# A change to a kernel

A Trainium2 kernel in raw Bass. Each change is traced through the code before it is run; then its result is given, and at the end why.

## The inputs

From the reference program:

~~~python
D_MODEL = 1024
BATCH = 1
SEQ = 256
DEPTH = 4
N_MIXERS = 3
BLOCK = 128
ROPE_THETA = 10000.0
NORM_EPS = 1e-6
A_HEADS = 8
A_HEAD_DIM = D_MODEL // (2 * A_HEADS)
A_V_DIM = 2 * A_HEAD_DIM
A_IN = 4 * A_HEADS * A_HEAD_DIM + A_HEADS * A_V_DIM
B_HEADS = 16
B_HEAD_DIM = D_MODEL // B_HEADS
B_IN = 3 * B_HEADS * B_HEAD_DIM
C_HEADS = 16
C_KV_HEADS = 2
C_GROUP = C_HEADS // C_KV_HEADS
C_HEAD_DIM = 64
WINDOW = 128
C_IN = (C_HEADS + 2 * C_KV_HEADS) * C_HEAD_DIM
ROPE_DIM = 64
FFN_HIDDEN = -(-8 * D_MODEL // (3 * 256)) * 256
N_A = (DEPTH + 2) // 3
N_B = (DEPTH + 1) // 3
N_C = DEPTH // 3
DEPTH_2 = 1
PLE_DIM = 256
HEAD_DIM = 64
ATTN_WIDTH = D_MODEL // 2
ATTN_HEADS = ATTN_WIDTH // HEAD_DIM
SSM_WIDTH = D_MODEL - ATTN_WIDTH
SSM_GROUP = 16
SSM_GROUPS = SSM_WIDTH // SSM_GROUP
SSM_STATE = 64
MIX_WIDTH = ATTN_WIDTH + SSM_WIDTH
IN_WIDTH = 4 * ATTN_WIDTH + 2 * SSM_WIDTH
DILATED_CONFIGS = ((128, 1), (512, 4), (2048, 16))
BLOCK_Q = 128
EPS = 1e-6
DT_MIN = 1e-3
def setup_inputs(seed=0):
    out = dict(first_inputs(seed))
    for name, value in second_inputs(seed + 1).items():
        if name != "x":
            out[name + "_2"] = value
    return out
def setup_inputs(seed=0):
    import zlib
    import numpy as np
    out = dict(_drawn_inputs(seed))
    spreads = {}
    factors = {'c_sinks': 3.933,
     'mix_norm_2': 8.0,
     'q_norm_2': 8.0,
     'k_norm_2': 8.0,
     'lambda_re_2': 64.0,
     'lambda_im_2': 64.0,
     'log_dt_2': 64.0,
     'b_re_2': 64.0,
     'b_im_2': 64.0,
     'c_re_2': 64.0,
     'c_im_2': 64.0,
     'w_glu_2': 4.431,
     'b_glu_2': 64.0,
     'ple_norm_2': 64.0,
     'p_2': 2.914,
     'w_ple_gate_2': 4.347,
     'w_ple_proj_2': 2.92}
    for name, (base, spread) in spreads.items():
        noise = np.random.default_rng([zlib.crc32(name.encode()), seed]).standard_normal(out[name].shape)
        drawn = base * np.exp(spread * noise) if base else spread * noise
        out[name] = __import__('jax').numpy.asarray(drawn.astype(out[name].dtype))
    for name, factor in factors.items():
        out[name] = (out[name] * factor).astype(out[name].dtype)
    return out
~~~

## The kernel

This version passes the check below. Parts that the changes do not touch are left out, as marked.

~~~python
import math
from contextlib import ExitStack
import numpy as np
import concourse.bass as bass
from concourse import mybir
F32 = mybir.dt.float32
F32R = mybir.dt.float32r
I32 = mybir.dt.int32
ALU = mybir.AluOpType
ACT = mybir.ActivationFunctionType
AX = mybir.AxisListType.X
P = 128
TOK = 256
M = TOK // P
D = 1024
KT = D // P
HALF = 32
HD = 64
# ... lines 19 to 22 left out
RING = 3
UNIT = 2048
DEPTH = 4
SSM_COL = 512
CH = 16
TILES = 16
# ... lines 29 to 74 left out
D_GROUPS = (("q", 0), ("k", 0), ("q", 2), ("k", 2), ("q", 4), ("q", 6), ("k", 4), ("k", 6))
# ... lines 76 to 86 left out
PROJ, OUT_A, GLU, OUT_S = L_UNITS, L_UNITS + 1, L_UNITS + 3, L_UNITS + 4
RAW_UNITS = 4
C_ACC = {(0, 0): 0, (0, 1): 7, (1, 0): 1, (1, 1): 2}
def col_units(cols):
    out = []
    for c in range(0, cols, 512):
        n = min(512, cols - c)
        kt = UNIT // n
        out.append([(c, n, k, kt) for k in range(0, KT, kt)])
    return out
def in_chunks(kind):
    if kind == "window":
        return [[(c, 256, 0, KT)] for c in (1024, 0, 256, 512, 768)]
    chunks = col_units(MIXER[kind]["cols"])
    return [chunks[c] for c in D_ORDER]
def out_chunks():
    first, second = col_units(D)
    return [[first[0], second[0]], [first[1], second[1]]]
G_ROWS = 4 * DEPTH + 2
MIX_ROW, PLE_ROW = 4 * DEPTH, 4 * DEPTH + 1
# ... lines 107 to 113 stand in the diff
        for _ in range(NCH - 1):
            out += gate_up + [(None, 0, 4)]
# ... lines 116 to 121 left out
def build(nc, a, out, layers=DEPTH):
    ctx = ExitStack()
    with ctx:
        def sb(name, shape, dt=F32):
            return ctx.enter_context(nc.sbuf_tensor(name, shape, dt))
        def sem(name):
            return ctx.enter_context(nc.semaphore(name))
# ... lines 129 to 132 left out
        tok = sb("tok", [P, M, D])
        xt_head = sb("xt_head", [P, KT, TOK], F32R)
        xt_rest = sb("xt_rest", [P, KT, TOK], F32R)
# ... lines 136 to 141 left out
        scr_v = sb("scr_v", [P, 2, 512])
# ... lines 143 to 183 left out
        gain_t = sb("gain_t", [P, KT, G_ROWS])
        rstd_post = sb("rstd_post", [P, M])
        rcp_l = sb("rcp_l", [P, 2, 4])
        PAR = 2 * TILES + 4 + 4 + 2
        s5_par_t = sb("s5_par_t", [P, PAR])
# ... lines 189 to 198 left out
        gain_rows = scr_a[0:MIX_ROW, :]
# ... lines 200 to 230 left out
        ps = ctx.enter_context(nc.psum_tensor("ps", [P, 8, 512], F32))
# ... lines 232 to 241 left out
        const_in = sem("const_in")
        ident_in = sem("ident_in")
        masks_in = sem("masks_in")
# ... lines 245 to 251 stand in the diff
        head_done = sem("head_done")
        rest_done = sem("rest_done")
        unit_used = sem("unit_used")
        evac_v = sem("evac_v")
        rope_made = sem("rope_made")
        rope_added = sem("rope_added")
# ... lines 258 to 263 left out
        gain_rows_in = sem("gain_rows_in")
        gain_turned = sem("gain_turned")
        late_rows_in = sem("late_rows_in")
        late_turned = sem("late_turned")
        late_there = sem("late_there")
# ... lines 269 to 272 left out
        xt_ready = sem("xt_ready")
        xt_head_done = sem("xt_head_done")
        xt_rest_done = sem("xt_rest_done")
# ... lines 276 to 290 left out
        trig_done = sem("trig_done")
# ... lines 292 to 346 left out
        OUT_UNITS = sum(len(c) for c in col_units(D))
        FFN_UNITS = 3 * NCH
        TOTAL = sum(units_of(k) + OUT_UNITS + FFN_UNITS for k in layer_names) + units_of("dilated") + 1 + OUT_UNITS + 1 + OUT_UNITS
# ... lines 350 to 354 left out
        FIRST_GATE = TOTAL - OUT_UNITS
# ... lines 356 to 366 left out
        def quarters(u):
            return 4 * u if u <= FIRST_RAW else 4 * (u - RAW_UNITS)
        TURNS = sum({"diff": 8, "stick": len(B_TURNS), "window": 5}[k] for k in layer_names) + 9
        GLU_AT = ((4, 0), (5, 0), (7, 0), (7, TOK))
# ... lines 371 to 376 stand in the diff
            return [tiles2(t_[:, 512 * half:512 * half + 512]) for t_ in tabs[g]]
        GATE_TURNS = ((0, 0), (1, 0), (0, 1), (1, 1))
        def raw(u):
# ... lines 380 to 385 stand in the diff
            return [(slice(n * t, n * t + n), gain_t[:, k0 + t, row:row + 1], 1 if n == 512 else t % 2) for t in range(kt)]
        def acc_bank(kind, m, c):
            return {"diff": 2 + 2 * m + c, "stick": 2 + m + 2 * c, "window": C_ACC[m, c]}[kind]
# ... lines 389 to 398 left out
        def diff_turned(i):
            what, first = D_GROUPS[i]
# ... lines 401 to 429 left out
        def cols_of(c):
            return slice(512 * c, 512 * c + 512)
# ... lines 432 to 441 left out
        @block.sync
# ... lines 443 to 450 stand in the diff
                elif u == FIRST_GATE + RING:
                    sp.wait_ge(unit_used, FIRST_GATE - RING + 1)
                elif u >= RING and raw_unit(u - RING):
                    sp.wait_ge(unit_used, u - RING + 1)
# ... lines 455 to 461 stand in the diff
                s = kmaj(w)[:, k:k + kt, c:c + n]
                load(u, 0, v[:, 0:kt // 2, :], s[:, 0:kt // 2, :], v[:, kt // 2:kt, :], s[:, kt // 2:kt, :])
            u = 0
            for li, kind in enumerate(layer_names):
                for w, chunks in ((w_in[kind][inst[li]], in_chunks(kind)), (w_out[kind][inst[li]], out_chunks())):
                    for chunk in chunks:
                        for c, n, k, kt in chunk:
# ... lines 469 to 475 stand in the diff
                gate, up, down = (kmaj(a[f"ffn_w_{n}"][li]) for n in ("gate", "up", "down"))
                def load_gu(u, more, k, col):
# ... lines 478 to 494 left out
            first, second = out_chunks()
# ... lines 496 to 501 left out
            for i, (c, m, lo, hi, _) in enumerate(LAST_PARTS):
                w = slice(512 * c + lo, 512 * c + hi)
                sp.wait_ge(x_out, i + 1)
                sp.dma_start(out[0, P * m:P * m + P, w], x[:, m, w]).then_inc(out_done, 16)
            sp.wait_ge(out_done, 16 * len(LAST_PARTS))
# ... lines 507 to 512 left out
        def _(pool):
# ... lines 514 to 550 left out
            def s5_loads():
                pool.memset(qkv[:, 0, 1536:2560], 0.0).then_inc(wide_zero, 1)
                for r_, n_ in enumerate(("re", "im")):
# ... lines 554 to 559 stand in the diff
            for r_, name in enumerate(("lambda_re_2", "lambda_im_2")):
                pool.dma_start(s5_rows[TILES * r_:TILES * r_ + TILES, :], a[name][0].rearrange("(i g) n -> i (g n)", g=2)).then_inc(late_rows_in, 16)
# ... lines 562 to 573 left out
            pool.tensor_copy(ident_r[:, :], C("ident"))
# ... lines 575 to 627 left out
        def _(act):
# ... lines 629 to 638 left out
            def head(u, more=0, between=None, some=(0, 4)):
                if isinstance(more, int) and more == 0 and u >= TOTAL:
                    return
                s = u % RING
# ... lines 643 to 650 stand in the diff
                    act.wait_ge(unit_used, u - RING + 1 + more * RING)
                for i, (w, by, count) in enumerate(quarters_of(u, some)[0]):
                    if between and i == 1:
                        between()
                    ins = act.activation(w_head[:, s, w], raw(u)[:, w], ACT.Copy, scale=1.0 if by is None else by)
                    if count:
                        ins.then_inc(head_done, count)
            def entry(by_half, split=None, norm=True, groups=range(4), there=None):
                for g in groups:
                    n["xt"] += 1
                    act.wait_ge(xt_ready, n["xt"])
                    act.activation(group(xt_head, g, by_half), group_bank(g, by_half), ACT.Copy).then_inc(xt_head_done, 1)
                    if g == 1 and split is not None:
                        head(split)
                if norm:
                    square_of_x(0, there)
                    square_of_x(1, there)
            def gate_turned(i):
                m, c = GATE_TURNS[i]
                n["xt"] += 1
                act.wait_ge(xt_ready, n["xt"])
                act.activation(group(xt_head, 2 * m + c, True), group_bank(i, True), ACT.Copy).then_inc(xt_head_done, 1)
            def square_of_x(m, there=None):
# ... lines 674 to 680 stand in the diff
                for m, c, bank, ready in some:
                    act.wait_ge(*(ready if isinstance(ready, tuple) else (bank_ready, n["bank"] + ready)))
# ... lines 683 to 700 left out
            def window(u):
                def turned(i):
                    n["turn"] += 1
                    act.wait_ge(turn_ready, n["turn"])
                    act.activation(win_turned(i), ps[:, 6, :].rearrange("p (t c) -> p t c", t=2), ACT.Copy).then_inc(turn_used, 1)
                def spread_out(t):
                    act.wait_ge(t_ready, n["pair"] + t + 1)
                    if t >= 4:
                        act.wait_ge(o_ready, n["o"] + t - 3)
                    for c in range(2):
                        last = act.activation(win_p(t)[:, 384 * c:384 * c + 384], win_s(t)[:, c, 0:384], ACT.Copy)
                    last.then_inc(t_done, 1)
# ... lines 713 to 786 left out
            def diff(u, first):
# ... lines 788 to 793 left out
                def turned(i):
                    n["turn"] += 1
                    act.wait_ge(turn_ready, n["turn"])
                    act.activation(diff_turned(i), ps[:, diff_turn_bank(i), :].rearrange("p (t c) -> p t c", t=2), ACT.Copy).then_inc(turn_used, 1)
                def spread_out(t):
                    act.wait_ge(t_ready, n["pair"] + t + 1)
                    act.activation(spread(t), ps[:, 5, 0:384], ACT.Copy).then_inc(t_done, 1)
# ... lines 801 to 815 left out
                def xt(g):
                    n["xt"] += 1
                    act.wait_ge(xt_ready, n["xt"])
                    act.activation(group(xt_head, g, False), diff_xt(g), ACT.Copy).then_inc(xt_head_done, 1)
                for s in range(12):
# ... lines 821 to 830 left out
                    if 5 <= s < 11:
# ... lines 832 to 837 stand in the diff
                        for t in range(4):
# ... lines 839 to 852 left out
            def stick(u):
# ... lines 854 to 860 left out
                def turned(i, bank):
                    n["turn"] += 1
                    act.wait_ge(turn_ready, n["turn"])
                    act.activation(diff_turned(i), ps[:, bank, :].rearrange("p (t c) -> p t c", t=2), ACT.Copy).then_inc(turn_used, 1)
# ... lines 865 to 966 left out
            def dilated(u):
# ... lines 968 to 971 left out
                def turned(dst, bank, by=1.0):
                    n["turn"] += 1
                    act.wait_ge(turn_ready, n["turn"])
                    act.activation(dst, ps[:, bank, :].rearrange("p (t c) -> p t c", t=2), ACT.Copy, scale=by).then_inc(turn_used, 1)
# ... lines 976 to 994 left out
                def spread_out(t):
                    act.wait_ge(t_ready, n["pair"] + t + 1)
                    if t:
                        act.wait_ge(o_ready, n["o"] + t)
                    for c in range(2):
                        last = act.activation(d_spread[c], ps[:, 2 + c, 0:MAP], ACT.Copy)
                    last.then_inc(t_done, 1)
# ... lines 1002 to 1051 left out
                proj_copied(1)
                turned(gs_t[:, 2:4, :], 7)
# ... lines 1054 to 1063 stand in the diff
                head(u + OUT_S)
                head(u + OUT_S + 1)
# ... lines 1066 to 1079 left out
            def rotary():
                act.wait_ge(ang_done, 1)
                act.activation(cosb[:, :, 0:HALF], ang[:, 1, :, :], ACT.Sin)
                act.activation(cosb[:, :, HALF:HD], ang[:, 1, :, :], ACT.Sin)
                act.activation(sinb[:, :, 0:HALF], ang[:, 0, :, :], ACT.Sin, scale=-1.0)
                act.activation(sinb[:, :, HALF:HD], ang[:, 0, :, :], ACT.Sin).then_inc(trig_done, 1)
# ... lines 1086 to 1099 stand in the diff
                if kind == "diff":
                    u = diff(u, li == 0)
                elif kind == "stick":
# ... lines 1103 to 1118 left out
            for j, m, lo, hi, ready in LAST_PARTS:
                act.wait_ge(*((bank_ready, n["bank"] + ready) if ready < 3 else (unit_used, u + ready - 1)))
                act.activation(qkv[:, m, 512 * j + lo:512 * j + hi], ps[:, 2 * j + m + lo // 256, 0:hi - lo], ACT.Sigmoid, scale=rstd_x[:, m:m + 1]).then_inc(evac_a, 1)
            assert u + 4 == TOTAL
        @block.vector
        def _(dve):
# ... lines 1125 to 1129 left out
            def rest(u, more=0, some=(0, 4)):
# ... lines 1131 to 1133 left out
                these, there = quarters_of(u, some)
# ... lines 1135 to 1144 left out
            def xt_rest_of(g, by_half):
                n["xt"] += 1
                dve.wait_ge(xt_head_done, n["xt"])
                dve.tensor_tensor(group(xt_rest, g, by_half), group_bank(g, by_half), group(xt_head, g, by_half).bitcast(F32),
                                  ALU.subtract).then_inc(xt_rest_done, 1)
# ... lines 1150 to 1317 left out
            def dilated(u):
# ... lines 1319 to 1383 left out
                def ssm_rest_of(j):
                    dve.wait_ge(ssm_head, j + 1)
                    dve.tensor_tensor(xt_rest[:, 4 + j, :], gs_t[:, j, :], xt_head[:, 4 + j, :].bitcast(F32), ALU.subtract).then_inc(ssm_rest, 1)
# ... lines 1387 to 1411 left out
                turned_in(5)
# ... lines 1413 to 1420 stand in the diff
                gated(3)
                turned_in(7)
# ... lines 1423 to 1440 left out
                def added(m, c, there):
                    w = cols_of(c)
                    dve.wait_ge(*there)
# ... lines 1444 to 1460 left out
            def window(u):
# ... lines 1462 to 1473 left out
                def peak(t):
                    b, scale = t % 2, HD ** -0.5
# ... lines 1476 to 1538 left out
            def diff(u, li, o_before):
# ... lines 1540 to 1582 left out
                def xt(g):
                    n["xt"] += 1
                    dve.wait_ge(xt_head_done, n["xt"])
# ... lines 1586 to 1593 stand in the diff
                        xt(1)
                        xt(0)
# ... lines 1596 to 1616 left out
            def stick(u):
# ... lines 1618 to 1626 left out
                def turned_out(j):
                    dve.wait_ge(unit_used, u + 2 * j + 2)
                    what, scale = (k_t, 1.0) if j % 2 else (q_t, HD ** -0.5)
                    by = rstd_row[:, :].unsqueeze(1).to_broadcast([P, 2, TOK])
                    for b in range(2):
                        first = 4 * (j // 2) + 2 * b
# ... lines 1633 to 1673 left out
            def ffn(u, widen=False):
# ... lines 1675 to 1689 left out
                def hidt(c, more=0):
                    dve.wait_ge(hidt_head, f + c + 1 + more)
                    dve.tensor_tensor(in_order(ht_rest), arrived, in_order(ht_head).bitcast(F32), ALU.subtract).then_inc(hidt_rest, 1)
# ... lines 1693 to 1718 left out
                dve.tensor_tensor(LAST_HT[1], ps[:, 6, :].rearrange("p (t c) -> p t c", t=2), LAST_HT[0].bitcast(F32), ALU.subtract)\
                   .then_inc(hidt_rest, 1)
# ... lines 1721 to 1732 stand in the diff
            for m in range(M):
                last = dve.tensor_scalar(ang[:, 0, m, :], C("inv_freq"), pos_f[:, m:m + 1], None, ALU.mult)
# ... lines 1735 to 1737 left out
            step(dve.tensor_scalar(ang[:, 2:4, :, :], ang[:, 2:4, :, :], ROUND, None, ALU.subtract))
            f2 = lambda lo: ang[:, lo:lo + 2, :, :].rearrange("p a m h -> p (a m h)")
# ... lines 1740 to 1760 stand in the diff
                if kind == "diff":
                    u = diff(u, li, o_a[li] - 8)
                elif kind == "stick":
# ... lines 1764 to 1779 left out
        def _(pe):
            n = dict(xt=0, turn=0, ev_a=0, ev_v=0, rope=0, tok=0, x=0, o_a=0, o_v=0, pair=0, o=0, ffn=0)
            ident = C("ident")
            def product(out_, kmaj_tiles, t, m, s, off, width, first, last):
                hd, rt = (x_[:, t, P * m:P * m + P] for x_ in kmaj_tiles)
                wh, wr = w_head[:, s, off:off + width], w_rest[:, s, off:off + width]
                pe.matmul(out_, hd, wh, start=first, stop=False)
                pe.matmul(out_, hd, wr, start=False, stop=False)
                return pe.matmul(out_, rt, wh, start=False, stop=last)
            def by_heads(out_, kmaj_tiles, t, m, s, off, width, first=False):
                return pe.matmul(out_, kmaj_tiles[0][:, t, P * m:P * m + P], w_head[:, s, off:off + width], start=first, stop=False)
            def by_w_rest(out_, kmaj_tiles, t, m, s, off, width, last=False):
                return pe.matmul(out_, kmaj_tiles[0][:, t, P * m:P * m + P], w_rest[:, s, off:off + width], start=False, stop=last)
            def by_x_rest(out_, kmaj_tiles, t, m, s, off, width, last=False):
                return pe.matmul(out_, kmaj_tiles[1][:, t, P * m:P * m + P], w_head[:, s, off:off + width], start=False, stop=last)
            def part(which, w, out_, m, t, s, off, width, last=False):
                return pe.matmul(out_, (xt_head, xt_rest)[which][:, t, P * m:P * m + P], w[:, s, off:off + width], start=False, stop=last)
            XT = (xt_head, xt_rest)
# ... lines 1798 to 1811 left out
            def late_entry(u, half_ready=None):
                base = entering["base"]
                def heads(g):
                    half, m = g % 2, g // 2
                    pe.wait_ge(xt_head_done, base + g + 1)
                    for t in range(4):
                        pe.wait_ge(head_done, quarters(u + half) + t + 1)
                        by_heads(ps[:, m, :], XT, 4 * half + t, m, (u + half) % RING, 512 * t, 512, half + t == 0)
                def w_rests(g, last=False):
                    half, m = g % 2, g // 2
                    for t in range(4):
                        pe.wait_ge(rest_done, quarters(u + half) + t + 1)
                        ins = by_w_rest(ps[:, m, :], XT, 4 * half + t, m, (u + half) % RING, 512 * t, 512, last and t == 3)
                    return ins
                def x_rests(g, last=False):
                    half, m = g % 2, g // 2
                    pe.wait_ge(xt_rest_done, base + g + 1)
                    for t in range(4):
                        ins = by_x_rest(ps[:, m, :], XT, 4 * half + t, m, (u + half) % RING, 512 * t, 512, last and t == 3)
                    return ins
# ... lines 1832 to 1847 left out
            def narrow_entry(u, posts):
                base = entering["base"]
# ... lines 1850 to 1857 left out
                def heads(g):
                    pe.wait_ge(xt_head_done, base + g + 1)
                    part_of(0, w_head, g, head_done)
                def w_rests(g):
                    part_of(0, w_rest, g, rest_done)
                def x_rests(g, last=False):
                    pe.wait_ge(xt_rest_done, base + g + 1)
                    return part_of(1, w_head, g, None, last)
# ... lines 1866 to 1881 left out
                x_rests(3, True).then_inc(unit_used, 1)
            def closing_products(kind, u, xt, second, after_turns):
                def bank(m, c):
                    return ps[:, acc_bank(kind, m, c), :]
                pe.wait_ge(xt_head_done, xt + 4)
# ... lines 1887 to 1889 left out
                for c in range(2):
                    for k in (6, 7):
                        by_w_rest(bank(0, c), XT, k, 0, (u + c) % RING, 512 * (k % 4), 512)
                    pe.wait_ge(xt_rest_done, xt + 4)
# ... lines 1894 to 1896 left out
                for c in range(2):
                    for k in range(second[c], KT):
                        if c == 1 and k == KT - after_turns:
                            first_half_turned()
                        last = product(bank(1, c), XT, k, 1, (u + c) % RING, 512 * (k % 4), 512, k == 0, k == KT - 1)
# ... lines 1902 to 1941 stand in the diff
                        pe.wait_ge(rest_done, quarters(u) + t + 1)
                        last = product(ps[:, 2, :], XT, k0 + t, 0, u % RING, width * t, width, k0 + t == 0, k0 + t == KT - 1)
# ... lines 1944 to 1956 left out
            def gains_turned():
                pe.wait_ge(gain_rows_in, 16)
                R = MIX_ROW
                for k in range(KT):
                    last = pe.transpose(ps[:, 5, R * k:R * k + R], gain_rows[:, P * k:P * k + P], ident[0:R, 0:R])
                last.then_inc(gain_turned, 1)
            def late_rows_turned():
                pe.wait_ge(late_rows_in, 16 * 10)
                R = G_ROWS - MIX_ROW
                for k in range(KT):
                    pe.transpose(ps[:, 5, R * k:R * k + R], late_rows[:, P * k:P * k + P], ident[0:R, 0:R])
                pe.transpose(ps[:, 5, KT * R:KT * R + PAR], s5_rows, ident[0:PAR, 0:PAR]).then_inc(late_turned, 1)
# ... lines 1969 to 1976 left out
            def dilated(u):
# ... lines 1978 to 2025 left out
                def weights_turned(t):
                    pe.wait_ge(e_done, pair + t + 1)
                    for c in range(2):
                        for i, src in enumerate((d_seg(1, c)[:, 0:P], d_seg(1, c)[:, P:2 * P], d_seg(0, c))):
                            last = pe.transpose(ps[:, 2 + c, P * i:P * i + P], src, ident)
                    last.then_inc(t_ready, 1)
# ... lines 2032 to 2041 left out
                def o_turn(g):
                    pe.wait_ge(tok_ready, tok_ + 2 * g + 2)
                    for t in range(2):
                        for m in range(M):
                            k = 2 * g + t
# ... lines 2047 to 2053 stand in the diff
                    raw_there(u + PROJ)
                    for j in range(2):
# ... lines 2056 to 2060 left out
                def out_a(c, tiles, m):
                    unit = u + OUT_A + c
# ... lines 2063 to 2075 left out
                def out_s(c, m, between=None):
                    unit = u + OUT_S + c
                    for t in range(4):
# ... lines 2079 to 2081 left out
                        pe.wait_ge(rest_done, quarters(unit) + 2 * (t // 2) + 2)
                        last = product(ps[:, out_unit(c, m), :], XT, 4 + t, m, unit % RING, 512 * t, 512, False, t == 3)
                    last.then_inc(unit_used if m else bank_ready, 1)
                def out_s_both(c):
                    unit = u + OUT_S + c
# ... lines 2087 to 2166 left out
                pe.wait_ge(t_done, pair + 3)
                scores(3)
# ... lines 2169 to 2178 stand in the diff
                for m in range(M):
                    out_a(1, (0, 1), m)
# ... lines 2181 to 2194 left out
                there, base = xs(), n["xt"]
                def turned(i):
                    m, c = GATE_TURNS[i]
                    pe.wait_ge(*there[i])
                    if i >= 2:
                        pe.wait_ge(xt_rest_done, base + i - 1)
                    for t in range(4):
                        last = pe.transpose(ps[:, 6 + i % 2, P * t:P * t + P], x[:, m, P * (4 * c + t):P * (4 * c + t) + P], ident)
                    last.then_inc(xt_ready, 1)
                    n["xt"] += 1
                def gate_products(i):
                    m, c = GATE_TURNS[i]
                    unit = u + OUT_S + 2 + c
                    pe.wait_ge(xt_head_done, base + i + 1)
                    for t in range(4):
                        pe.wait_ge(head_done, quarters(unit) + t + 1)
                        by_heads(ps[:, m, :], XT, 4 * c + t, m, unit % RING, 512 * t, 512, c + t == 0)
                    for t in range(4):
                        pe.wait_ge(rest_done, quarters(unit) + t + 1)
                        by_w_rest(ps[:, m, :], XT, 4 * c + t, m, unit % RING, 512 * t, 512)
                    pe.wait_ge(xt_rest_done, base + i + 1)
# ... lines 2216 to 2225 left out
                turned(3)
                gate_products(1).then_inc(unit_used, 1)
                gate_products(2)
# ... lines 2229 to 2235 stand in the diff
                def unit(s):
# ... lines 2237 to 2239 left out
                    for t in range(4):
                        pe.wait_ge(rest_done, 4 * (u + s) + t + 1)
                        for m in range(M):
                            last = product(ps[:, 2 * (j % 2) + m, :], XT, 4 * half + t, m, (u + s) % RING, 512 * t, 512,
                                           half + t == 0, half == 1 and t == 3)
                    last.then_inc(unit_used, 1)
                def turn_group(i):
                    what, first = D_GROUPS[i]
                    pe.wait_ge(rope_added, rope_ + M * (D_CHUNK[i] + 1))
                    if i == 7:
                        pe.wait_ge(late_there, 1)
                    if i == 7:
                        pe.wait_ge(t_done, pair + 3)
                    elif i not in D_SIDE and i:
# ... lines 2254 to 2259 left out
                def scores(t):
                    if t == 0:
                        pe.wait_ge(const_in, 16)
# ... lines 2263 to 2274 left out
                def weights_turned(t):
                    if t == 0:
                        pe.wait_ge(turn_used, tr + 3)
                    elif t == 3:
                        pe.wait_ge(turn_used, tr + 8)
                    if t:
                        pe.wait_ge(t_done, pair + t)
                    pe.wait_ge(w_done, pair + t + 1)
                    for i in range(3):
                        last = pe.transpose(ps[:, 5, P * i:P * i + P], mix[:, t % 2, P * i:P * i + P], ident)
                    last.then_inc(t_ready, 1)
# ... lines 2286 to 2297 left out
                def tok_turned(g):
# ... lines 2299 to 2307 left out
                    last.then_inc(xt_ready, 1)
                def out_tile(unit_, c, t, m):
                    return product(ps[:, 2 + 2 * m + c, :], XT, t, m, unit_ % RING, 512 * (t % 4), 512, t == 0, t == KT - 1)
                def out_products(unit_, c, k, m):
                    out_tile(unit_, c, k, m)
# ... lines 2313 to 2318 stand in the diff
                        scores(s - 4)
# ... lines 2320 to 2329 left out
                pe.wait_ge(rest_done, 4 * (u + 13))
                pe.wait_ge(evac_a, ev_a + 2)
                pe.wait_ge(xt_rest_done, xt + 2)
# ... lines 2333 to 2337 left out
                pe.wait_ge(rest_done, 4 * (u + 14))
# ... lines 2339 to 2345 left out
                pe.wait_ge(rest_done, 4 * (u + 15))
                pe.wait_ge(xt_rest_done, xt + 3)
# ... lines 2348 to 2396 left out
                def weights_turned(t):
                    pe.wait_ge(e_done, pair + t + 1)
                    b = t % 2
                    for c in range(2):
                        for i, run in enumerate((seg(pr, b, 1, c)[:, 0:P], seg(pr, b, 1, c)[:, P:2 * P], seg(pr, b, 0, c))):
                            last = pe.transpose(win_s(t)[:, c, P * i:P * i + P], run, ident)
                    last.then_inc(t_ready, 1)
# ... lines 2404 to 2607 left out
            def ffn(u):
# ... lines 2609 to 2627 left out
                def down(u, c, more=0, first=False):
                    pe.wait_ge(hidt_rest, f + c + 1 + more)
                    tiles = [(t, m, j) for t in range(2) for m in range(M) for j in range(2)]
# ... lines 2631 to 2685 left out
            for li, kind in enumerate(layer_names):
                m_ = MIXER[kind]
                if kind == "window":
                    narrow_entry(u, 2 * li)
# ... lines 2690 to 2699 stand in the diff
                    u = window(u)
                late_entry(u)
# ... lines 2702 to 2723 left out
~~~

## The check

Each version is built for the chip and then run in the instruction-level simulator with its race detector on. The run must end, and the outputs must be finite and agree with the reference within bounds. A version can fail by a data race, a semaphore race, a deadlock, NaN or inf, wrong values, a read of memory that it has not written, or a refusal by the build. The simulator fills memory that was never written with NaN and refuses most reads of bytes that still belong to an earlier tile. The race detector takes semaphore waits and drains, with what follows from them, as order. Queue order serves between TensorE's matmuls and transposes, except in the row-tile case below; on another engine it does not order a compute instruction's write after an earlier compute instruction's read, whatever the distance. It also counts as data races, when nothing orders them, two engines on one PSUM bank and 32-partition quadrant, reads included; two matmuls from different row tiles of one tiling mode into one bank and quadrant; and two Pool instructions in which different Q7 cores both read or both write the same 16 partitions, the cores being counted from each operand's start partition. A wait on an engine's compute instruction covers its earlier compute instructions. Most reads of SBUF or PSUM bytes last written under another tensor's name are refused, padding included.

## Change 1, to the kernel above

~~~diff
--- before.py
+++ after.py
@@ -107,7 +107,7 @@
 def weight_units():
     out = []
     for li, kind in enumerate(LAYERS):
-        out += [(4 * li, k, kt) for ch in in_chunks(kind) for _, _, k, kt in ch]
+        out += [(4 * li if li else None, k, kt) for ch in in_chunks(kind) for _, _, k, kt in ch]
         out += [(None, k, kt) for ch in out_chunks() for _, _, k, kt in ch]
         gate_up = [(4 * li + 2, k, 4) for k in (0, 4)]
         out += gate_up
@@ -245,7 +245,9 @@
         masks_done = sem("masks_done")
         pos_in = sem("pos_in")
         small_in = sem("small_in")
-        x_in = [sem(f"x_in{m}") for m in range(M)]
+        x_in = [sem(f"x_in{g}") for g in range(2 * M)]
+        first_in = sem("first_in")
+        fill_there = sem("fill_there")
         gain_in = sem("gain_in")
         raw_in = [sem(f"raw_in{i}") for i in range(RING)]
         gate_raw_in = sem("gate_raw_in")
@@ -371,6 +373,8 @@
         def glu_bank(j):
             bank, at = GLU_AT[j]
             return ps[:, bank, at:at + TOK]
+        def raw_count(u):
+            return 32 * (u // RING + 1) - (0 if u % RING else 16)
         def raw_unit(u):
             return FIRST_RAW <= u < FIRST_RAW + RAW_UNITS
         def half_tiles(g, half):
@@ -380,6 +384,8 @@
             return qkv[:, 0, 0:UNIT] if u == FIRST_GATE else w_raw[:, u % RING, :]
         def pieces(u):
             row, k0, kt = WEIGHTS[u]
+            if u == 0:
+                return [(slice(512 * t, 512 * t + 512), None, 1) for t in range(4)]
             if row is None:
                 return [(slice(1024 * h, 1024 * h + 1024), None, 2) for h in range(2)]
             n = UNIT // kt
@@ -443,8 +449,10 @@
         def _(sp):
             first = CONSTS["inv_freq"][1]
             sp.dma_start(const[:, 0:first], a["constants"][:, 0:first]).then_inc(ident_in, 16)
-            sp.dma_start(gain_rows, a["norm_gains"].rearrange("l r d -> (l r) d")).then_inc(gain_rows_in, 16)
-            sp.dma_start(x[:, 0, :], a["x"][0, 0:P, :]).then_inc(x_in[0], 16)
+            def x_load(g):
+                m, w = g // 2, cols_of(g % 2)
+                sp.dma_start(x[:, m, w], a["x"][0, P * m:P * m + P, w]).then_inc(x_in[g], 16)
+            x_load(0)
             def load(u, more, dst1, src1, dst2, src2):
                 if u == FIRST_GATE:
                     sp.wait_ge(tok_ready, TOK_PARTS)
@@ -455,7 +463,9 @@
                 elif u >= RING:
                     sp.wait_ge(rest_done, quarters(u - RING) + 4 + more * 4)
                 there = gate_raw_in if u == FIRST_GATE else raw_in[u % RING]
-                sp.dma_start(dst1, src1).then_inc(there, 16)
+                sp.dma_start(dst1, src1).then_inc(there if u else first_in, 16)
+                if u == 0:
+                    x_load(2)
                 sp.dma_start(dst2, src2).then_inc(there, 16)
             def load_cols(u, w, c, n, k, kt):
                 v = raw(u).rearrange("p (t n) -> p t n", n=n)
@@ -469,7 +479,8 @@
                             load_cols(u, w, c, n, k, kt)
                             u += 1
                             if u == 1:
-                                sp.dma_start(x[:, 1, :], a["x"][0, P:2 * P, :]).then_inc(x_in[1], 16)
+                                x_load(1)
+                                x_load(3)
                             if u == 3:
                                 sp.dma_start(const[:, first:N_CONST], a["constants"][:, first:N_CONST]).then_inc(const_in, 16)
                                 sp.dma_start(masks_raw, a["constants"][:, N_CONST:]).then_inc(masks_in, 16)
@@ -554,6 +565,7 @@
                     pool.dma_start(b_in[:, r_, :, :], a[f"b_{n_}_2"][0].rearrange("(i g) n c -> (g n) i c", g=2)).then_inc(s5_in2, 16)
                     pool.dma_start(c_in[:, r_, :, :], a[f"c_{n_}_2"][0].rearrange("g c n -> (g c) n").rearrange("(k p) n -> p k n", p=P))\
                         .then_inc(s5_in2, 16)
+            pool.wait_ge(raw_in[0], 16)
             pool.dma_start(pos_i[:, :], a["positions"][0].rearrange("(m p) -> p m", p=P), allow_slow_non_contiguous=True).then_inc(pos_in, 16)
             for r_, name in enumerate(("mix_norm_2", "ple_norm_2")):
                 pool.dma_start(late_rows[r_:r_ + 1, :], a[name]).then_inc(late_rows_in, 16)
@@ -643,8 +655,10 @@
                 assert not raw_unit(u)
                 if u == FIRST_GATE:
                     act.wait_ge(gate_raw_in, 32)
+                elif u == 0 and isinstance(more, int) and more == 0 and some[0] == 0:
+                    act.wait_ge(first_in, 16)
                 else:
-                    act.wait_ge(raw_in[s], 32 * (u // RING + (0 if u == FIRST_GATE + RING else 1)) + more * 32)
+                    act.wait_ge(raw_in[s], raw_count(u) - (32 if u == FIRST_GATE + RING else 0) + more * 32)
                 if u == FIRST_GATE:
                     act.wait_ge(unit_used, u - 3 * RING + 1)
                 elif u >= RING:
@@ -674,7 +688,8 @@
                 if n["x"]:
                     act.wait_ge(x_ready, n["x"] - 4 + (there or (2, 4))[m])
                 else:
-                    act.wait_ge(x_in[m], 16)
+                    act.wait_ge(x_in[2 * m], 16)
+                    act.wait_ge(x_in[2 * m + 1], 16)
                 n["sq"] += 1
                 square(x[:, m, :], sq4[:, m, 0:1], (sq_done, n["sq"]))
             def squares_of(some):
@@ -832,6 +847,8 @@
                         spread_out(s - 5)
                     if s >= 4:
                         exp(s - 4)
+                    if first and s == 0:
+                        rotary()
                     if first and s == 2:
                         lambdas()
                     if s == 10:
@@ -1054,10 +1071,10 @@
                 spread_out(2)
                 o_copied(0)
                 exp(3)
-                spread_out(3)
                 act.preload_act_table_set("gelu_and_others")
                 gelu(0)
                 gelu(1)
+                spread_out(3)
                 gelu(2)
                 o_copied(1)
                 gelu(3)
@@ -1086,14 +1103,26 @@
             def lambdas():
                 act.wait_ge(lam_sum, 1)
                 act.activation(lam_e[:, :, :], lam_s[:, :, :], ACT.Exp).then_inc(lam_exp, 1)
-            entry(True, norm=False, groups=(0, 1))
+            def first_heads(g):
+                n["xt"] += 1
+                act.wait_ge(xt_ready, n["xt"])
+                for t in range(4):
+                    k = 4 * (g % 2) + t
+                    last = act.activation(xt_head[:, k, P * (g // 2):P * (g // 2) + P], ps[:, 6 + g // 2, P * t:P * t + P], ACT.Copy,
+                                          scale=gain_t[:, k, 0:1])
+                last.then_inc(xt_head_done, 1)
+            act.dma_start(gain_rows, a["norm_gains"].rearrange("l r d -> (l r) d")).then_inc(gain_rows_in, 16)
             act.wait_ge(gain_there, 1)
-            head(0)
+            first_heads(0)
+            head(0, some=(0, 2))
+            first_heads(2)
+            head(0, some=(2, 4))
+            first_heads(1)
             head(1)
-            rotary()
-            entry(True, norm=False, groups=(2,))
+            first_heads(3)
             head(2)
-            entry(True, groups=(3,))
+            square_of_x(0)
+            square_of_x(1)
             u = 0
             for li, kind in enumerate(layer_names):
                 n["rstd"] += 1
@@ -1413,8 +1442,8 @@
                 peak(2)
                 gated(1)
                 turned_out(5)
+                turned_in(6)
                 peak(3)
-                turned_in(6)
                 gated(2)
                 y_out(2)
                 turned_out(6)
@@ -1586,8 +1615,13 @@
                     dve.tensor_tensor(group(xt_rest, g, False), diff_xt(g), group(xt_head, g, False).bitcast(F32), ALU.subtract)\
                        .then_inc(xt_rest_done, 1)
                 for s in range(12):
+                    if li == 0 and s == 1:
+                        dve.wait_ge(trig_done, 1)
+                        dve.wait_ge(const_in, 16)
                     if s in (1, 2, 5, 7):
                         chunk_out(s // 2)
+                    if li == 0 and s == 3:
+                        late_copies()
                     if s >= 4:
                         peak(s - 4)
                     if s == 11:
@@ -1721,12 +1755,26 @@
                 rest(v + 6 + RING, some=(2, 4))
                 n["ffn"] += 1
                 return u + FFN_UNITS
+            def first_rest(g):
+                n["xt"] += 1
+                dve.wait_ge(xt_head_done, n["xt"])
+                for t in range(4):
+                    k, w = 4 * (g % 2) + t, slice(P * (g // 2), P * (g // 2) + P)
+                    last = dve.scalar_tensor_tensor(xt_rest[:, k, w], ps[:, 6 + g // 2, P * t:P * t + P], gain_t[:, k, 0:1],
+                                                    xt_head[:, k, w].bitcast(F32), ALU.mult, ALU.subtract)
+                last.then_inc(xt_rest_done, 1)
+            dve.memset(scr_v[:, 0, 0:2 * P], 0.0).then_inc(fill_there, 1)
             dve.wait_ge(gain_turned, 1)
             dve.tensor_copy(gain_t[:, :, 0:MIX_ROW], ps[:, 5, 0:KT * MIX_ROW].rearrange("p (k r) -> p k r", k=KT)).then_inc(gain_there, 1)
             dve.wait_ge(gain_there, 1)
-            xt_rest_of(0, True)
-            xt_rest_of(1, True)
-            rest(0)
+            first_rest(0)
+            rest(0, some=(0, 2))
+            first_rest(2)
+            rest(0, some=(2, 4))
+            first_rest(1)
+            rest(1)
+            first_rest(3)
+            rest(2)
             dve.wait_ge(ident_in, 16)
             dve.wait_ge(pos_in, 16)
             step(dve.tensor_copy(pos_f[:, :], pos_i[:, :]))
@@ -1740,21 +1788,16 @@
             for part in (PI_A, PI_B, PI_C):
                 step(dve.scalar_tensor_tensor(f2(0), f2(2), -part, f2(0), ALU.mult, ALU.add))
             dve.tensor_scalar(f2(0), f2(0), 3.1415925, -3.1415925, ALU.min, ALU.max).then_inc(ang_done, 1)
-            rest(1)
-            R = KT * (G_ROWS - MIX_ROW)
-            dve.wait_ge(late_turned, 1)
-            dve.tensor_copy(gain_t[:, :, MIX_ROW:G_ROWS], ps[:, 5, 0:R].rearrange("p (k r) -> p k r", k=KT))
-            dve.tensor_copy(s5_par_t[:, :], ps[:, 5, R:R + PAR]).then_inc(late_there, 1)
-            xt_rest_of(2, True)
-            rest(2)
-            xt_rest_of(3, True)
             norm_of_x()
+            def late_copies():
+                R = KT * (G_ROWS - MIX_ROW)
+                dve.wait_ge(late_turned, 1)
+                dve.tensor_copy(gain_t[:, :, MIX_ROW:G_ROWS], ps[:, 5, 0:R].rearrange("p (k r) -> p k r", k=KT))
+                dve.tensor_copy(s5_par_t[:, :], ps[:, 5, R:R + PAR]).then_inc(late_there, 1)
             o_a, o_sum = {}, 0
             for li, kind in enumerate(layer_names):
                 o_sum += 8 if kind == "diff" else 0
                 o_a[li] = o_sum
-            dve.wait_ge(trig_done, 1)
-            dve.wait_ge(const_in, 16)
             u = 0
             for li, kind in enumerate(layer_names):
                 m_ = MIXER[kind]
@@ -1902,40 +1945,66 @@
                     last.then_inc(unit_used, 1)
                 if not after_turns:
                     first_half_turned()
-            def entry(u, waits, by_half, second=1, between=lambda: None):
-                def transposes(g):
-                    pe.wait_ge(*waits[g])
+            def opening():
+                def filled(count):
+                    for _ in range(count):
+                        pe.matmul(ps[:, 4, 0:P], scr_v[:, 0, 0:P], scr_v[:, 0, P:2 * P], start=True, stop=True)
+                def turned(g):
+                    pe.wait_ge(x_in[g], 16)
                     if n["xt"] >= 2:
                         pe.wait_ge(xt_rest_done, n["xt"] - 1)
-                    if by_half:
-                        blocks = [(4 * (g % 2) + t, g // 2) for t in range(4)]
-                    else:
-                        blocks = [(2 * g + t, m) for t in range(2) for m in range(M)]
-                    for i, (k, m) in enumerate(blocks):
-                        last = pe.transpose(ps[:, 6 + g % 2, P * i:P * i + P], (x if by_half else tok)[:, m, P * k:P * k + P], ident)
+                    for t in range(4):
+                        k, m = 4 * (g % 2) + t, g // 2
+                        last = pe.transpose(ps[:, 6 + m, P * t:P * t + P], x[:, m, P * k:P * k + P], ident)
                     last.then_inc(xt_ready, 1)
                     n["xt"] += 1
-                def products(g):
-                    half = g % 2 if by_half else g // 2
-                    unit = u + second * half
-                    pe.wait_ge(xt_rest_done, base + g + 1)
-                    for t in range(4) if by_half else (2 * (g % 2), 2 * (g % 2) + 1):
-                        pe.wait_ge(rest_done, quarters(unit) + t + 1)
-                        for m in (g // 2,) if by_half else range(M):
-                            last = product(ps[:, m, :], XT, 4 * half + t, m, unit % RING, 512 * t, 512,
-                                           half + t == 0, half == 1 and t == 3)
-                    if g == 3 or g == (2 if by_half else 1):
-                        last.then_inc(unit_used, 1)
-                base = n["xt"]
-                transposes(0)
-                transposes(1)
-                products(0)
-                between()
-                transposes(2)
-                products(1)
-                transposes(3)
-                products(2)
-                products(3)
+                def heads(g, tiles=range(4)):
+                    half, m = g % 2, g // 2
+                    for t in tiles:
+                        pe.wait_ge(head_done, 4 * half + t + 1)
+                        by_heads(ps[:, m, :], XT, 4 * half + t, m, half, 512 * t, 512, half + t == 0)
+                def x_rests(g, tiles=range(4)):
+                    half, m = g % 2, g // 2
+                    for t in tiles:
+                        by_x_rest(ps[:, m, :], XT, 4 * half + t, m, half, 512 * t, 512)
+                def w_rests(g, tiles=range(4)):
+                    half, m = g % 2, g // 2
+                    for t in tiles:
+                        pe.wait_ge(rest_done, 4 * half + t + 1)
+                        last = by_w_rest(ps[:, m, :], XT, 4 * half + t, m, half, 512 * t, 512, half == 1 and t == 3)
+                    return last
+                pe.wait_ge(fill_there, 1)
+                filled(5)
+                gains_turned()
+                filled(2)
+                turned(0)
+                filled(3)
+                pe.wait_ge(xt_head_done, 1)
+                heads(0, (0, 1))
+                pe.wait_ge(xt_rest_done, 1)
+                x_rests(0, (0, 1))
+                turned(2)
+                w_rests(0, (0, 1))
+                heads(0, (2, 3))
+                x_rests(0, (2, 3))
+                w_rests(0, (2, 3))
+                turned(1)
+                pe.wait_ge(xt_head_done, 2)
+                heads(2)
+                pe.wait_ge(xt_rest_done, 2)
+                x_rests(2)
+                w_rests(2).then_inc(unit_used, 1)
+                turned(3)
+                pe.wait_ge(xt_head_done, 3)
+                heads(1)
+                pe.wait_ge(xt_rest_done, 3)
+                x_rests(1)
+                w_rests(1)
+                pe.wait_ge(xt_head_done, 4)
+                heads(3)
+                pe.wait_ge(xt_rest_done, 4)
+                x_rests(3)
+                w_rests(3).then_inc(unit_used, 1)
             def last_gate(u):
                 for c, width, k0, kt in col_units(D)[1]:
                     for t in range(kt):
@@ -2047,7 +2116,7 @@
                             last = pe.transpose(ps[:, 7, TOK * t + P * m:TOK * t + P * m + P], tok[:, m, P * k:P * k + P], ident)
                     last.then_inc(o_turned, 1)
                 def raw_there(unit):
-                    pe.wait_ge(raw_in[unit % RING], 32 * (unit // RING + 1))
+                    pe.wait_ge(raw_in[unit % RING], raw_count(unit))
                 def raw_w(unit, at, width):
                     return w_raw[:, unit % RING, at:at + width]
                 def project(m):
@@ -2169,10 +2238,10 @@
                 pe.wait_ge(o_there, 1)
                 values(2)
                 readout(2)
-                weights_turned(3)
                 pe.wait_ge(proj_out, 2 * M)
                 for m in range(M):
                     out_a(0, (0, 1), m)
+                weights_turned(3)
                 driven(7)
                 pe.wait_ge(o_done_v, n["o_v"] + 3)
                 values(3)
@@ -2229,7 +2298,7 @@
                 gate_products(3).then_inc(unit_used, 1)
                 n["turn"] += 9
                 return u + OUT_S + 2
-            def diff(u):
+            def diff(u, first):
                 tr, pair, xt, tok_, rope_, ev_a = (n[k] for k in ("turn", "pair", "xt", "tok", "rope", "ev_a"))
                 i_ = MAP * MASKS.index("window")
                 mask = masks_r[:, i_ + P:i_ + MAP]
@@ -2313,6 +2382,8 @@
                     return out_tile(unit_, c, k + 1, m)
                 for s in range(2, 12):
                     unit(s)
+                    if first and s == 3:
+                        late_rows_turned()
                     for i in D_SLOT.get(s, ()):
                         turn_group(i)
                     if s >= 4:
@@ -2690,10 +2761,9 @@
                 elif li:
                     late_entry(u)
                 else:
-                    gains_turned()
-                    entry(u, [(x_in[0], 16)] * 2 + [(x_in[1], 16)] * 2, True, between=late_rows_turned)
+                    opening()
                 if kind == "diff":
-                    u = diff(u)
+                    u = diff(u, li == 0)
                 elif kind == "stick":
                     u = stick(u)
                 else:
~~~

### Trace

1. Hunks in order.
 - `weight_units`: layer 0's input units get row None.
 - Semaphores: `x_in` becomes four; `first_in` and `fill_there` are new.
 - `raw_count`: 16 less on ring slot 0. `pieces(0)`: four unscaled pieces, count 1 each.
 - SP: x in quarters; unit 0's first half raises `first_in`; the gain-row load moves to ACT.
 - Pool: waits `raw_in[0]` at 16 before the position and late-row loads.
 - ACT: new `head` waits, `square_of_x` on two semaphores, `first_heads`; `rotary` goes to diff step 0, dilated `spread_out(3)` after `gelu(1)`.
 - DVE: `first_rest`, a memset of `scr_v`, `late_copies` at diff step 3, `trig_done`/`const_in` waits at step 1, `turned_in(6)` before `peak(3)`.
 - PE: `opening` replaces `entry` (banks 0, 1, 4, 5, 6, 7); `weights_turned(3)` after `out_a(0, ...)`; `late_rows_turned` after unit 3 of layer 0.

2. Raw counts. Unit 0 puts 16 on `first_in` and 16 on `raw_in[0]`; unit 3 adds 32. `raw_count(0)` = 16, `raw_count(3)` = 48, `raw_count(1)` = 32. FIRST_GATE uses its own semaphore, and FIRST_GATE+3 is the last unit (OUT_UNITS = 4), so the minus 32 applies once. `head(0, some=(0, 2))` reads columns 0 to 1023, exactly `dst1`; `some=(2, 4)` waits `raw_in[0]` at 16. Could Pool's wait at 16 be met by unit 3 instead? Load 3 waits `rest_done` of unit 0, which follows the ACT wait for those same 16. The counts agree.

3. Gain moved to x. `gain_t[:, k, 0:1]` multiplies tile k in `first_heads`, and `first_rest` forms ps·gain − head. Units 0 to 11 of layer 0 all take raw weights and all read this XT, so each product carries the gain once. Squares still read plain x. ACT takes a [P,1] scale; the DVE instruction has one PSUM tensor, one SBUF tensor and an SBUF pointer scalar, all from partition 0. The Trainium skill's one-PSUM-input rule for VectorE is kept.

4. Opening, first trips. `turned(0)` writes bank 6, `turned(2)` bank 7, `turned(1)` bank 6 after `xt_rest_done` 1, `turned(3)` bank 7 after 2. ACT and DVE run groups 0, 2, 1, 3, so the counts 1 to 4 match PE's waits. `heads(0)` starts bank 0 and `heads(2)` bank 1; unit 1 starts nothing. `head(1)` raises `head_done` by 2 at a time, 6 then 8, meeting waits 5 to 8. `unit_used` rises twice, after each unit's last reader.

5. Filler. `dve.memset(scr_v[:, 0, 0:2 * P], 0.0)` covers the exact bytes read, and PE waits `fill_there`. Bank 4 has no other user yet. Can DVE rewrite `scr_v` under the last `filled(3)`? `first_rest(2)` follows `xt_ready` of `turned(2)`, a later PE instruction, so no.

6. `gain_rows` lies in `scr_a`. ACT waits `gain_there` before its squares, so PE's read of the rows is over. PE's `ident_in` wait is not in the removed lines; where it stands is left out.

7. Rotary. ACT waits `ang_done`, then raises `trig_done`; DVE waits it before `chunk_out(0)`. DVE raises `ang_done` before its loop, so no cycle shows. Whether `ang` or the late rows share bytes with something is left out.

8. What did the removed `entry` order? Formerly `late_rows_turned` ran before `transposes(2)`, and DVE's read of bank 5 preceded `xt_rest_of(2, True)`; PE waited that `xt_rest_done` in `products(2)`. PE thus held the completion of the late copies before any diff turn group. The new place gives that edge up.

9. Who writes bank 5 after `late_rows_turned` at PE step 3? `weights_turned(t)` does. `weights_turned(0)` waits `turn_used, tr + 3` and `w_done` of pair 0. The latter hangs on the softmax that begins with DVE `peak(0)` at step 4, after `late_copies` in DVE's program, so weights 0 looks ordered.

10. Do turn groups use bank 5? Group 7 waits `t_done, pair + 3`, the release of bank 5 by `spread_out(2)`, and `weights_turned(3)` waits turn 8. By the same pattern `weights_turned(0)`, whose only PSUM destination is bank 5, waits three turns: a group among 0, 1, 2 sits there, most naturally group 2. The table `diff_turn_bank` itself is left out.

11. Is that early group ordered after `late_copies`? Its waits are `rope_added` at its chunk and, `if i == 7`, `late_there`. Groups 0 to 2 are q0, k0, q2: tiles in chunks 0 and 1, whose `chunk_out` DVE does at steps 1 and 2, before `late_copies` at step 3. Group 1 needs chunk 1, which ends with unit 3, so it and group 2 come at PE step 3 or later, behind `late_rows_turned`. They must come before `weights_turned(0)`, near step 5.

12. Could `rest_done` give the edge? PE's `unit(s)` waits the rest of unit s. With units 0 to 2 done before DVE's loop and about one per step after, unit 5's rest belongs to step 2, still ahead of `late_copies`. `const_in` in `scores(0)` says nothing about DVE's copy. So nothing printed holds the group's transpose off bank 5 while DVE reads `ps[:, 5, 0:R]` and the S5 rows. The Trainium skill states that a TensorE write and a VectorE read of one bank and quadrant collide and the hardware does not arbitrate.

13. A correction in scope: lines 2254 to 2259 and `D_SLOT` are left out, so step 12 depends on the bank read off the `tr + 3` wait, and a hidden order is not excluded. If that group used another bank, `late_there` at group 7 and the `w_done` chain would suffice.

14. Dilated. `weights_turned(3)` writes banks 2 and 3 after `t_done, pair + 3`, already waited before `scores(3)`. `spread_out(3)` after two gelus needs PE to pass `proj_out`; `proj_copied(1)` precedes on ACT. `turned_in(6)` formerly followed `peak(3)` directly; its PE source is left out. No cycle shows.

15. Weighing. Counts, gain placement and the opening hold. The serious finding is bank 5: removing the entry-time edge leaves `late_there` waited only at group 7, while an earlier group appears to write the bank during DVE's late copy. The forecast is a data race there, with moderate confidence because the bank table is unseen.

Verdict before the run: it fails with a data race (chance of passing: 42 in 100).

### Result

The version failed with a data race.

~~~text
PsumBankConflict: PSUM bank conflict (core 0): PE WRITE(ps) and the earlier DVE READ(ps) both use PSUM bank 5, partitions 0-31, and nothing orders them: the earlier instruction is DVE instruction #70 and engine PE is only synchronized with DVE instructions through #66.
Prior Instruction I-3060 : DVE TensorCopy out=[dt.float32@s5_par_t_set:[[42, 128], [1, 42]]] in=[dt.float32@ps_set+2576:[[4096, 128], [1, 42]]]  update:S[late_there]++1
Current Instruction I-6155 :  PE Matmult wait:S[rope_added]>=2 out=[dt.float32@ps_set+2560:[[4096, 128], [1, 128]]] in=[dt.float32@const_set:[[674, 128], [1, 128]], dt.float32@qkv_set+256:[[6144, 128], [1, 128]]] start_tensor_calc=True stop_tensor_calc=True is_transpose=True tile_size=(128, 128) tile_position=(0, 0) 
~~~

## Trying a fix

Steps 8 to 12 found it: I-6155 is group 2 (`qkv_set+256`, bank 5, `rope_added` 2), and I-3060, DVE #70, is the second late copy; PE knows DVE through #66. A repair must make group 2 wait `late_there`; group 7's wait comes too late.

~~~diff
--- before.py
+++ after.py
@@ -2316,5 +2316,5 @@
                     what, first = D_GROUPS[i]
                     pe.wait_ge(rope_added, rope_ + M * (D_CHUNK[i] + 1))
-                    if i == 7:
+                    if i in (2, 7):
                         pe.wait_ge(late_there, 1)
                     if i == 7:
~~~

`late_there` rises with the second DVE copy and covers the first, so group 2 and every later PE write to bank 5 follow both reads. PE has already issued `late_rows_turned`, so DVE likely reaches the copies without group 2. The risks are a cycle through the left-out ACT order of `turned` and `head`, and a second fault over the bytes of the late rows, which PE now reads later. Both look less likely than a pass. Chance of passing: 80 in 100.

The patched version passed the check.

The pass shows neither the cycle nor the clash over the late rows' bytes that the forecast feared; the patched version was not run on a chip. The patch cures the fault and keeps `late_copies` at diff step 3. The forecast's "must" was too strict: any order that puts group 2 after the second late copy would do, and the wait on `late_there` is one such order. The wait kept at group 7 is redundant if PE issues group 2 before group 7, an order that the left-out `D_SLOT` sets.

## Why change 1 failed

The rule comes from the check and from the PSUM page of the Trainium skill: PE and DVE may not touch one PSUM bank and quadrant without an order between them. Before the change, DVE made the late copies ahead of `xt_rest_of(2, True)`, and PE waited for that `xt_rest_done` in `products(2)`, before any turn group.

A run on a chip could go wrong too: such a pair, when its accesses overlap in time, raises `PSUM_COLLISION` and can return wrong reads, and the transpose writes over the very S5 columns being copied.

The trace in hindsight. Steps 8 to 12 decided it and hold in what they conclude: step 8 found the lost `xt_rest_done` edge, step 10 picked group 2 on bank 5, and step 12 found no substitute. Recounted: `raw_count` gives 16, 32 and 48 for units 0, 1 and 3, and unit 0 brings `head_done` to 4 before `head(1)` takes it to 6 and 8.

Three points rested on left-out lines: group 2's bank was inferred from `tr + 3`; "Group 1 needs chunk 1" and group 2's place behind it rested on unseen tables; "unit 5's rest belongs to step 2" was a guess. The message settles the bank, chunk 0 for group 2 and the missing order. The trace named no second fault, and the patched version showed none.

To carry over. When a late PSUM copy is moved out of an entry phase, list the removed semaphore waits that ordered its read, then check that each other engine's first later access to that bank and quadrant, not just some later one, is ordered after the copy, by the copy's own signal or through other waits.
